# A change to a kernel

A Trainium2 kernel in raw Bass. Each change is traced through the code before it is run; then its result is given, and at the end why.

## The inputs

From the reference program:

~~~python
D_MODEL = 1024
BATCH = 1
SEQ = 512
DEPTH = 2
CHUNK = 64
Q_BLOCK = 128
NORM_EPS = 1e-6
ROPE_THETA = 500000.0
A_HEADS = 8
A_KV_HEADS = 2
A_HEAD_DIM = 64
IDX_HEADS = 4
IDX_DIM = 64
TOPK_MAX = 256
ROT_DIM = A_HEAD_DIM // 4
B_HEADS = 8
B_HEAD_DIM = 64
B_LEFT_CHUNKS = 8
B_MAX_REL = 128
C_HEADS = 4
C_HEAD_DIM = 128
C_CONV = 4
A_WIDTH = A_HEADS * A_HEAD_DIM
A_KV_WIDTH = A_KV_HEADS * A_HEAD_DIM
B_WIDTH = B_HEADS * B_HEAD_DIM
C_WIDTH = C_HEADS * C_HEAD_DIM
BRANCH_WIDTH = 512
N_BRANCH = 3
IN_SPLITS = (A_WIDTH, A_KV_WIDTH, A_KV_WIDTH, IDX_HEADS * IDX_DIM, IDX_DIM, IDX_HEADS, A_WIDTH,
             B_WIDTH, B_WIDTH, B_WIDTH, B_WIDTH,
             C_WIDTH, C_WIDTH, C_WIDTH, C_HEADS, C_HEADS, C_WIDTH, C_WIDTH,
             N_BRANCH * D_MODEL)
IN_WIDTH = sum(IN_SPLITS)
kernel_name = 'hybrid_dsa_chunkattn_mlstm_block'
_drawn_inputs = setup_inputs
def setup_inputs(seed: int = 0) -> dict:
    key = jax.random.key(seed)
    ks = jax.random.split(key, 13)
    f32 = jnp.float32
    x = jax.random.normal(ks[0], (BATCH, SEQ, D_MODEL), f32)
    norm_g = 1.0 + 0.01 * jax.random.normal(ks[1], (DEPTH, D_MODEL), f32)
    w_in = jax.random.normal(ks[2], (DEPTH, D_MODEL, IN_WIDTH), f32) * D_MODEL ** -0.5
    b_in = 0.01 * jax.random.normal(ks[3], (DEPTH, IN_WIDTH), f32)
    f_bias = jax.random.uniform(ks[4], (DEPTH, C_HEADS), f32, 3.0, 6.0)
    conv_w = jax.random.normal(ks[5], (DEPTH, C_CONV, 2 * C_WIDTH), f32) * C_CONV ** -0.5
    conv_b = 0.01 * jax.random.normal(ks[6], (DEPTH, 2 * C_WIDTH), f32)
    rel_bias = 0.1 * jax.random.normal(ks[7], (DEPTH, B_HEADS, 2 * B_MAX_REL + 1), f32)
    c_norm_w = 1.0 + 0.01 * jax.random.normal(ks[8], (DEPTH, C_WIDTH), f32)
    w_branch = jax.random.normal(ks[9], (DEPTH, N_BRANCH, BRANCH_WIDTH, D_MODEL), f32) * BRANCH_WIDTH ** -0.5
    w_out = jax.random.normal(ks[10], (DEPTH, D_MODEL, D_MODEL), f32) * D_MODEL ** -0.5
    final_g = 1.0 + 0.01 * jax.random.normal(ks[11], (D_MODEL,), f32)
    return {'x': x, 'norm_g': norm_g, 'w_in': w_in, 'b_in': b_in, 'f_bias': f_bias, 'conv_w': conv_w,
            'conv_b': conv_b, 'rel_bias': rel_bias, 'c_norm_w': c_norm_w, 'w_branch': w_branch,
            'w_out': w_out, 'final_g': final_g}
def setup_inputs(seed=0):
    import zlib
    import numpy as np
    out = dict(_drawn_inputs(seed))
    spreads = {}
    factors = {'norm_g': 4.762, 'conv_b': 8.0, 'rel_bias': 8.0, 'c_norm_w': 8.0, 'final_g': 5.656}
    for name, (base, spread) in spreads.items():
        noise = np.random.default_rng([zlib.crc32(name.encode()), seed]).standard_normal(out[name].shape)
        drawn = base * np.exp(spread * noise) if base else spread * noise
        out[name] = __import__('jax').numpy.asarray(drawn.astype(out[name].dtype))
    for name, factor in factors.items():
        out[name] = (out[name] * factor).astype(out[name].dtype)
    return out
~~~

## The kernel

This version passes the check below. Parts that the changes do not touch are left out, as marked.

~~~python
from contextlib import ExitStack
import concourse.bass as bass
from concourse import mybir
F32 = mybir.dt.float32
F32R = mybir.dt.float32r
BF16 = mybir.dt.bfloat16
ALU = mybir.AluOpType
ACT = mybir.ActivationFunctionType
P = 128
DEPTH, SEQ, D = 2, 512, 1024
NT = SEQ // P
DC = D // P
HEADS, HD = 8, 64
IDX_HEADS = 4
TOPK = 128
CH = 4
# ... lines 17 to 21 left out
U_IQ, U_IK, U_SMALL, U_AK, U_AV, U_AQ = 0, 2, 3, 4, 5, 6
U_BQ, U_BK, U_BV, U_CQ, U_CK, U_CV, U_AZ, U_BZ, U_CO, U_CZ = 10, 14, 18, 22, 26, 30, 34, 38, 42, 46
PROJ = 50
MIX = DC * 6
UNITS = PROJ + MIX + DC
U_OUT = PROJ + MIX
# ... lines 28 to 44 stand in the diff
    STACK_AT[n] = [step]
# ... lines 46 to 52 stand in the diff
        seq.append(CUT)
        if n is not None:
            seq.append(("scores", n))
        flying.append(n)
        mlstm = any(m is not None and m >= 64 for m in flying[-4:])
        for back, kind in ((1, "exp"), (2, "turn_p"), (3, "values")) if mlstm else ((2, "exp"), (3, "turn_p"), (4, "values")):
# ... lines 59 to 64 left out
    def units(a, b):
        seq.extend(("unit", u) for u in range(a, b))
    def index(t):
        for h in range(IDX_HEADS):
# ... lines 69 to 83 stand in the diff
    units(7, 8)
    seq.append(("turn_v", U_AV))
    index(1)
    work = [("topk", (t, r, r + 1)) for t in (1, 2, 3) for r in range(TOPK // 8)]
# ... lines 88 to 175 left out
def interleave(steps):
    seq, groups = [], [[]]
    for step in steps:
# ... lines 179 to 183 left out
        elif step[0] == "unit":
            groups = [g for g in groups if g]
            at = 0
            for i, g in enumerate(groups):
                to = (i + 1) * PASSES // (len(groups) + 1)
                if to > at:
                    seq.append(("passes", (step[1], at, to)))
                    at = to
                seq.extend(g)
            seq.append(("passes", (step[1], at, PASSES)))
            seq.append(step)
            groups = [[]]
# ... lines 196 to 206 stand in the diff
GROUPS = 24
ROPE, ROPES = order("rope")
STACK_HI, STACKS = order("iq_hi", "ik_hi", "ak_hi", "aq_hi", "bq_hi", "bk_hi")
STACK_LO, _ = order("iq_lo", "ik_lo", "ak_lo", "aq_lo", "bq_lo", "bk_lo")
# ... lines 211 to 221 left out
def build(nc, x_in, x_tok_in, w_full, w_mix, params_in, rel_in, gains_in, consts_in, out, x_kept):
    ctx = ExitStack()
    with ctx:
# ... lines 225 to 239 left out
        xT = at("xT", [P, DC, SEQ], F32, r0)
# ... lines 241 to 245 left out
        sel_f = at("sel_f", [P, CH * P], F32, r6)
# ... lines 247 to 250 left out
        h_hi = at("h_hi", [P, DC, SEQ], F32R, rh)
        turned = at("turned", [P, NT, D], F32, rh)
        h_lo = sb("h_lo", [P, DC, SEQ], F32R)
# ... lines 254 to 284 left out
        stage = at("stage", [P, NT, D], F32, r4)
# ... lines 286 to 288 left out
        score = at("score", [P, 2, SEQ], F32, r5 + 1152 * 4)
# ... lines 290 to 294 left out
        consts = sb("consts", [P, KCOLS])
        ones = sb("ones", [P, SEQ])
        ident_b = sb("ident_b", [P, P], BF16)
        causal_b = sb("causal_b", [P, P], BF16)
        par_next = sb("par_next", [P, PCOLS])
        par = sb("par", [P, PCOLS])
# ... lines 301 to 303 left out
        prob = sb("prob", [P, 3, SEQ])
# ... lines 305 to 308 left out
        sel_r = sb("sel_r", [P, CH * P], F32R)
        decay_r = sb("decay_r", [P, 1280], F32R)
        pad = sb("pad", [P, 2, SEQ + 4])
        z_tanh = sb("z_tanh", [P, SEQ])
        z = sb("z", [P, SEQ])
        iw_row = at("iw_row", [IDX_HEADS, SEQ], F32, cursor[0] - ROW)
        gated = sb("gated", [P, SEQ])
# ... lines 316 to 321 left out
        row_sum = sb("row_sum", [P, 8])
        row_inv = sb("row_inv", [P, 4])
        floor_t = sb("floor_t", [P, NT, CH])
        tok = sb("tok", [P, NT])
# ... lines 326 to 328 left out
        ident = consts[:, K_ID:K_ID + P]
# ... lines 330 to 336 left out
        spare = psum("spare")
        def sem(name):
            return ctx.enter_context(nc.semaphore(name))
        consts_in_s, params_in_s, rel_in_s, x_in_s, out_s = (
            [sem("ident_loaded"), sem("consts_loaded"), sem("gains_loaded"), sem("sel_loaded")], sem("params_loaded"),
            [sem("rel_loaded0"), sem("rel_loaded1")], [sem(f"x_loaded{c}") for c in range(0, DC, 2)], sem("out_stored"))
        raw_full = [sem(f"raw_full{s}") for s in range(RAW)]
        w_hi_done, split_full, acc_full = sem("w_hi_done"), sem("split_full"), sem("acc_full")
        acc_free = [sem("acc_free0"), sem("acc_free1")]
        const_ready, ones_ready, par_done = sem("const_ready"), sem("ones_ready"), sem("par_done")
        sq_ready, mean_ready, std_ready = sem("sq_ready"), sem("mean_ready"), sem("std_ready")
        hf_ready, h_hi_ready, h_even, h_odd = sem("hf_ready"), sem("h_hi_ready"), sem("h_even"), sem("h_odd")
        tok_ready, spread_ready = sem("tok_ready"), sem("spread_ready")
        spare_full, spare_free = sem("spare_full"), sem("spare_free")
        evac, roped, conv_sum, conv_tanh, conv_done = (
            sem("evac"), sem("roped"), sem("conv_sum"), sem("conv_tanh"), sem("conv_done"))
        small_ready, score_part = sem("small_ready"), sem("score_part")
        score_full, score_free = sem("score_full"), [sem("score_free0"), sem("score_free1")]
        max_ready, prob_ready = sem("max_ready"), sem("prob_ready")
        turn_full, turn_free = sem("turn_full"), [sem("turn_free0"), sem("turn_free1")]
        out_full, out_free = sem("out_full"), sem("out_free")
        z_ready, gated_ready, y_hi_ready, y_ready = sem("z_ready"), sem("gated_ready"), sem("y_hi_ready"), sem("y_ready")
        neg_abs, log_ready, rows_ready, rows_hi = sem("neg_abs"), sem("log_ready"), sem("rows_ready"), sem("rows_hi")
        decay_ready, floor_ready, ones_col = sem("decay_ready"), sem("floor_ready"), sem("ones_col")
# ... lines 361 to 372 stand in the diff
        block = ctx.enter_context(nc.Block())
        @block.sync
        def _(sp):
            def load_x(c):
                sp.dma_start(xT[:, c:c + 2, :], x_in[c * P:(c + 2) * P, :].rearrange("(c p) n -> p c n", p=P)).then_inc(x_in_s[c // 2], 16)
            def load(l, u, slot, source, nk, back=RAW):
                sp.wait_ge(split_full, l * UNITS + u + (RAW + 1 - back))
                sp.dma_start(w_raw[:, slot, 0:nk, :], source).then_inc(raw_full[slot], 16)
# ... lines 381 to 404 stand in the diff
                        sp.dma_start(x_kept, xT[:, :, :].rearrange("p c n -> p (c n)")).then_inc(x_kept_s, 16)
                    if u == 46:
                        sp.wait_ge(score_full, l * SCORE_USES + SCORE_USE[("scores", 63)] + 1)
                        if l == 0:
                            sp.dma_start(xT[:, :, :], x_in.rearrange("(c p) n -> p c n", p=P)).then_inc(x_back_s, 16)
                        else:
                            sp.dma_start(xT[:, :, :].rearrange("p c n -> p (c n)"), x_kept).then_inc(x_back_s, 16)
# ... lines 412 to 422 left out
            for t in range(NT):
                for half in range(2):
                    sp.wait_ge(post_x[half], t + 1)
                sp.dma_start(out[t * P:(t + 1) * P, :], turned[:, t, :]).then_inc(out_s, 16)
            sp.wait_ge(out_s, 16 * NT)
        @block.gpsimd
        def _(pool):
            pool.sem_inc(split_full, RAW)
            pool.sem_inc(acc_full, SLOTS)
            pool.memset(ones[:], 1.0).then_inc(ones_ready, 1)
            pool.memset(pad[:], 0.0).then_inc(ones_ready, 1)
            pool.memset(decay_r[:].bitcast(F32), 0.0).then_inc(ones_ready, 1)
            for free in (*acc_free, spare_free, *score_free, *turn_free, out_free, mix_f, mix_ready, par_done):
                pool.sem_inc(free, FREE)
            def split(l, u, slot, raw, nk):
                pool.wait_ge(w_hi_done, l * UNITS + u + 1)
                for k in range(0, nk, PIECE):
                    part = slice(k, k + PIECE)
                    last = pool.tensor_tensor(w_lo[:, slot, part, :], w_raw[:, raw, part, :], w_hi[:, slot, part, :].bitcast(F32),
                                              ALU.subtract)
                last.then_inc(split_full, 1)
            for l in range(DEPTH):
                for u in range(3):
# ... lines 446 to 452 stand in the diff
                for u in range(3 + (PROJ - 3) // RAW * RAW, PROJ):
                    split(l, u, u % SLOTS, u % RAW, DC)
                with pool.Fori(0, DC // 2) as i:
                    for b in range(12):
                        split(l, i * 12 + (PROJ + b), b % SLOTS, (PROJ + b) % RAW, DC if b % 6 < 3 else BR)
                with pool.Fori(0, DC // RAW) as i:
# ... lines 459 to 461 left out
        def _(pe):
            pe.wait_ge(ones_ready, 3)
            def product(l, u, slot, uses, hi, lo, nk, first=0, to=PASSES, per_chunk=None):
                if first == 0:
                    pe.wait_ge(w_hi_done, l * UNITS + u + 1)
                    pe.wait_ge(acc_free[slot], l * (UNITS // 2) + uses + FREE)
                for i in range(first, min(to, 3 * nk)):
                    if i == 2 * nk:
                        pe.wait_ge(split_full, l * UNITS + u + (RAW + 1))
# ... lines 471 to 477 left out
            def use_spare(l, step):
                pe.wait_ge(spare_free, l * SPARE_USES + SPARE_USE[step] + 2 + FREE)
            def norm_sum(n):
                if n == 0:
                    pe.sem_inc(spare_full, 1)
                    return
                pe.wait_ge(spare_free, n * SPARE_USES + FREE)
# ... lines 485 to 488 left out
            def norm_spread(n):
                pe.wait_ge(spread_ready, n + 1)
                pe.matmul(spare[:, :], ones[:, 0:P], turn[:, :], start=True, stop=True).then_inc(spare_full, 1)
            def turn_x(c):
                pe.wait_ge(gain_ready, c + 1)
                if c >= 4:
                    pe.wait_ge(turned_free, c - 3)
                for t in range(NT):
                    last = pe.transpose((ps_s + ps_t)[c % 4][:, t * P:(t + 1) * P], x_gain[:, c, t * P:(t + 1) * P], ident)
# ... lines 498 to 507 stand in the diff
                        product(l, n, n % 2, n // 2, h_hi if n >= XG_UNITS else xg_hi, h_lo if n >= XG_UNITS else xg_lo, DC, first, to,
                                (lambda k: pe.wait_ge(xg_ready, l * DC + k + 1)) if n == 0 else
                                (lambda k: pe.wait_ge((h_even, h_odd)[k % 2], l * (DC // 2) + k // 2 + 1)) if n == XG_UNITS else None)
                    elif kind == "norm_sum":
                        norm_sum(l)
                    elif kind == "norm_spread":
                        norm_spread(l)
                    elif kind == "turn_iw":
                        use_spare(l, step)
                        pe.wait_ge(small_ready, l + 1)
                        pe.wait_ge(consts_in_s[0], 16)
# ... lines 519 to 624 left out
                product(l, U_OUT, 0, U_OUT // 2, merged_hi, merged_lo, DC, per_chunk=
                        lambda k: pe.wait_ge(mix_ready, l * DC + (k + 1 + FREE)))
# ... lines 627 to 635 left out
        def _(act):
# ... lines 637 to 640 left out
            def high_part(l, first, uses, b, nk=DC):
                raw, slot = b % RAW, b % SLOTS
                act.wait_ge(raw_full[raw], (l * RAW_USES[raw] + uses + (b // RAW + 1)) * 16)
                act.wait_ge(acc_full, l * UNITS + first + (b + 1))
                act.activation(w_hi[:, slot, 0:nk, :], w_raw[:, raw, 0:nk, :], ACT.Copy).then_inc(w_hi_done, 1)
            act.wait_ge(ones_ready, 1)
            act.activation(tok[:, 0:1], ones[:, 0:1], ACT.Sqrt)
            act.wait_ge(consts_in_s[2], 16)
            for c in range(DC):
                if c % 2 == 0:
                    act.wait_ge(x_in_s[c // 2], 16)
                act.activation(xg_hi[:, c, :], xT[:, c, :], ACT.Copy, scale=gains[:, c:c + 1]).then_inc(xg_hi_done, 1)
# ... lines 653 to 670 stand in the diff
                    act.wait_ge(x_step, l * DC + DC)
                    act.activation(xg_hi[:, DC - 1, :], xT[:, DC - 1, :], ACT.Copy, scale=gains[:, bass.ds(l * DC + (DC - 1), 1)])\
                       .then_inc(xg_hi_done, 1)
                    high_part(l, 0, 0, 1)
                def z_tile(zn, which):
                    return ((z_tanh[:, :], z[:, :]) if zn < 8 or zn % 2 == 0 else (prob[:, 0, :], prob[:, 1, :]))[which]
                def read_sums(n):
# ... lines 678 to 680 left out
                    if U_AZ <= n < U_CO or n >= U_CZ:
# ... lines 682 to 690 left out
                        act.sem_inc(free, 1)
                        act.sem_inc(evac, 1)
                        return
                    if U_CO <= n < U_CZ:
# ... lines 695 to 697 left out
                        act.activation((z_tanh, z)[n % 2][:, :], src, ACT.Tanh, bias=half, scale=0.5).then_inc(evac, 1)
                        act.wait_ge(evac, evacs(l, n))
                        act.sem_inc(free, 1)
                        return
                    scale = 1.0
                    if n < XG_UNITS:
                        act.activation(iq[:, n, :] if n < U_IK else ik[:, :], src, ACT.Copy).then_inc(evac, 1)
                        act.wait_ge(evac, evacs(l, n))
                        act.sem_inc(free, 1)
# ... lines 707 to 709 left out
                    elif U_AQ <= n < U_BQ:
                        dst, scale, bias = aq[:, n - U_AQ, :], HD ** -0.5, par_eighth[:, n:n + 1]
                    elif U_BQ <= n < U_BK:
                        dst, scale, bias = bq[:, n - U_BQ, :], HD ** -0.5, par_eighth[:, n:n + 1]
                    elif U_BK <= n < U_BV:
                        dst = bk[:, n - U_BK, :]
                    else:
                        dst = pad[:, n % 2, 3:3 + SEQ]
                        if n == U_AV:
                            act.wait_ge(h_even, (l + 1) * (DC // 2))
                            act.wait_ge(h_odd, (l + 1) * (DC // 2))
                        elif U_CQ <= n - 2 < U_CV:
                            act.wait_ge(conv_sum, l * 8 + n - 2 - U_CQ + 1)
                        elif n - 2 >= U_BV:
                            act.wait_ge(spare_full, l * SPARE_USES + SPARE_USE[("turn_v", n - 2)] + 3)
# ... lines 725 to 747 stand in the diff
                            dst = av[:, :, :]
                        else:
                            dst = bv[:, :, (n - U_BV) * P:(n - U_BV + 1) * P] if n < U_CQ else cv[:, :, n - U_CV, 0:P]
                        act.activation(dst, spare[:, :].rearrange("p (t c) -> p t c", t=NT), ACT.Copy).then_inc(spare_free, 1)
                    elif kind == "iq_hi":
# ... lines 753 to 760 left out
                    elif kind == "ik_hi":
                        act.wait_ge(roped, l * ROPES + ROPE[("rope", U_IK)] + 1)
                        act.activation(ik_s[:, 0, :], ik[:, :], ACT.Copy).then_inc(stack_hi, 1)
                    elif kind == "ak_hi":
                        act.wait_ge(roped, l * ROPES + ROPE[("rope", U_AK)] + 1)
                        act.wait_ge(score_full, l * SCORE_USES + SCORE_USE[("index", (NT - 1, IDX_HEADS - 1))] + 1)
# ... lines 767 to 770 left out
                    elif kind == "aq_hi":
                        act.wait_ge(roped, l * ROPES + ROPES)
                        if n >= 2:
                            act.wait_ge(score_full, l * SCORE_USES + SCORE_USE[("scores", (n - 1) * HEADS - 1)] + 1)
# ... lines 775 to 792 left out
                    elif kind == "index":
                        t, h = n
                        use = SCORE_USE[step]
# ... lines 796 to 805 left out
                    elif kind == "exp":
                        branch, h, t = item(n)
                        if branch != "c":
                            act.wait_ge(max_ready, l * 64 + n + 1)
                            act.activation(prob[:, n % 3, 0:(t + 1) * P], prob[:, n % 3, 0:(t + 1) * P], ACT.Exp,
                                           bias=neg_max[:, n % 4:n % 4 + 1], scale=-1.0,
                                           accum_out=row_sum[:, n % 8:n % 8 + 1]).then_inc(prob_ready, 1)
                        else:
                            use = SCORE_USE[("scores", n)]
# ... lines 815 to 851 left out
                with act.Fori(0, DC // 2) as i:
                    for j in range(2):
# ... lines 854 to 864 left out
                        act.wait_ge(mix_f, l * DC + i * 2 + (j + 1 + FREE))
                        act.activation(merged_hi[:, bass.ds(i * 2 + j, 1), :], gated[:, :].rearrange("p (a n) -> p a n", a=1), ACT.Copy,
                                       scale=0.5).then_inc(mix_hi, 1)
# ... lines 868 to 886 left out
            act.wait_ge(mean_ready, DEPTH + 1)
            act.activation(tok[:, :], tok[:, :], ACT.Sqrt).then_inc(std_ready, 1)
            act.wait_ge(tok_ready, DEPTH + 1)
# ... lines 890 to 896 stand in the diff
            count = [0]
            def link(ins):
                count[0] += 1
# ... lines 900 to 903 left out
            dve.wait_ge(consts_in_s[2], 16)
            for c in range(DC):
# ... lines 906 to 908 left out
                dve.scalar_tensor_tensor(xg_lo[:, c, :], xT[:, c, :], gains[:, c:c + 1], xg_hi[:, c, :].bitcast(F32),
                                         ALU.mult, ALU.subtract).then_inc(xg_ready, 1)
            dve.sem_inc(x_step, DC)
# ... lines 912 to 918 stand in the diff
                dve.tensor_scalar(tok[:, :], spare[:, 0:NT] if n else row_sum[:, 0:NT], 1.0 / D, EPS, ALU.mult, ALU.add)\
                   .then_inc(mean_ready, 1)
            def norm_factor(n):
                dve.wait_ge(std_ready, n + 1)
                dve.reciprocal(tok[:, :], tok[:, :]).then_inc(tok_ready, 1)
                dve.wait_ge(tok_ready, n + 1)
            def norms(n):
                norm_mean(n)
                norm_factor(n)
                dve.tensor_tensor(turn[:, :].rearrange("p (t q) -> p t q", t=NT), ident.unsqueeze(1).broadcast_to([P, NT, P]),
                                  tok[:, :].unsqueeze(2).broadcast_to([P, NT, P]), ALU.mult).then_inc(spread_ready, 1)
                dve.sem_inc(spare_free, 1)
                dve.wait_ge(spare_full, n * SPARE_USES + 2)
            for l in range(DEPTH):
                base[0] = l * DVE_STEPS + PRE
# ... lines 934 to 953 stand in the diff
                    elif kind == "unit" and n == U_SMALL:
                        dve.wait_ge(acc_full, l * UNITS + n + (SLOTS + 1))
                        src = acc[n % 2]
                        dve.wait_ge(par_done, l * 3 + 3 + FREE)
                        dve.tensor_scalar(i_row[:, :], src[32:32 + CH, :], par[32:32 + CH, n:n + 1], None, ALU.add)
                        dve.tensor_scalar(f_row[:, :], src[64:64 + CH, :], par[64:64 + CH, n:n + 1],
# ... lines 960 to 962 left out
                        dve.sem_inc(acc_free[n % 2], 1)
                        dve.sem_inc(small_ready, 1)
                    elif kind == "turn_iw":
                        dve.wait_ge(spare_full, l * SPARE_USES + SPARE_USE[step] + 3)
                        link(dve.tensor_copy(iw[:, :, :], spare[:, 0:NT * IDX_HEADS].rearrange("p (t h) -> p t h", t=NT)))
                        dve.sem_inc(spare_free, 1)
                    elif kind == "rope":
                        dve.wait_ge(evac, evacs(l, n))
                        t = (iq[:, n, :] if n < U_IK else ik[:, :] if n == U_IK else ak[:, :] if n == U_AK else aq[:, n - U_AQ, :])
                        if n < XG_UNITS:
                            link(dve.tensor_tensor(t, t, spare[:, :], ALU.mult))
                            link(dve.tensor_scalar(t, t, par[:, n:n + 1], None, ALU.add))
                            if n == XG_UNITS - 1:
                                dve.wait_ge(consts_in_s[1], 16)
# ... lines 977 to 983 stand in the diff
                        dve.tensor_tensor(t, t, turn[:, :], ALU.add).then_inc(roped, 1)
                        dve.wait_ge(roped, l * ROPES + ROPE[step] + 1)
                    elif kind == "index":
# ... lines 987 to 993 stand in the diff
                        else:
                            dve.scalar_tensor_tensor(dst, prob[:, h % 2, 0:w], iw[:, t, h:h + 1], dst, ALU.mult, ALU.add)\
                               .then_inc(score_part, 1)
# ... lines 997 to 999 left out
                    elif kind == "iq_lo":
                        dve.wait_ge(stack_hi, l * STACKS + STACK_HI[("iq_hi", n)] + 1)
# ... lines 1002 to 1006 left out
                    elif kind == "ik_lo":
                        dve.wait_ge(stack_hi, l * STACKS + STACK_HI[("ik_hi", n)] + 1)
                        dve.tensor_tensor(ik_s[:, 1, :], ik[:, :], ik_s[:, 0, :].bitcast(F32), ALU.subtract).then_inc(stack_ready, 1)
# ... lines 1010 to 1024 left out
                    elif kind == "bq_lo":
                        dve.wait_ge(stack_hi, l * STACKS + STACK_HI[("bq_hi", n)] + 1)
                        p, q = (0, HD) if n % 2 == 0 else (HD, 0)
                        dve.tensor_tensor(bq_s[n % 2][q:q + HD, :], bq[p:p + HD, n // 2, :], bq_s[n % 2][p:p + HD, :].bitcast(F32),
                                          ALU.subtract).then_inc(stack_ready, 1)
                    elif kind == "bk_lo":
                        dve.wait_ge(stack_hi, l * STACKS + STACK_HI[("bk_hi", n)] + 1)
                        p = n % 2 * HD
                        for o in (0, HD):
                            last = dve.tensor_tensor(bk_s[n % 2][1][o:o + HD, :], bk[p:p + HD, n // 2, :],
                                                     bk_s[n % 2][0][p:p + HD, :].bitcast(F32), ALU.subtract)
                        last.then_inc(stack_ready, 1)
                    elif kind == "topk":
# ... lines 1038 to 1046 stand in the diff
                                                   0.5 * (TAKEN + INADMISSIBLE), NEG, ALU.is_gt, ALU.mult))
                    elif kind == "conv":
                        n, part = n
                        dve.wait_ge(evac, evacs(l, U_CQ + n))
                        x = pad[:, n % 2, :]
# ... lines 1052 to 1059 left out
                    elif kind == "conv_gate":
                        dve.wait_ge(conv_tanh, l * 8 + n + 1)
                        dst = cq[:, n, :] if n < CH else ck[:, n - CH, :]
                        dve.scalar_tensor_tensor(dst, z_tanh[:, :], 1.0, turn[:, :], ALU.add, ALU.mult).then_inc(conv_done, 1)
                        dve.wait_ge(conv_done, l * 8 + n + 1)
                    elif kind == "scores":
                        branch, h, t = item(n)
                        use = SCORE_USE[step]
# ... lines 1068 to 1087 stand in the diff
                            dve.wait_ge(turn_full, l * ITEMS + n + 1)
                            dve.wait_ge(prob_ready, l * ITEMS + n + 1)
                            dve.wait_ge(out_full, l * ITEMS + n - 1)
                            w = (t + 1) * P
                            dve.scalar_tensor_tensor(prob_t[:, n % 2, 0:w], ps_t[n % 2][:, 0:w], 0.25 * P ** -0.5, prob[:, n % 3, 0:w],
# ... lines 1093 to 1103 stand in the diff
                            dst = (att["a"][:, t, (h - 3) * HD:(h + 1) * HD].rearrange("p (g d) -> p g d", g=4) if branch == "a"
                                   else att["b"][:, :, h * HD:(h + 1) * HD])
                            dve.tensor_tensor(dst, ps_o[:, 0:4 * HD].rearrange("p (g d) -> p g d", g=4),
                                              row_inv[:, :].unsqueeze(2).broadcast_to([P, 4, HD]), ALU.mult).then_inc(out_free, 1)
                        else:
# ... lines 1109 to 1114 left out
                            dve.tensor_tensor(att["c"][:, t - 1:t + 1, h * P:(h + 1) * P], pair[:, :, 0:P],
                                              inv.broadcast_to([P, 2, P]), ALU.mult).then_inc(out_free, 1)
                    elif kind in ("z_a", "z_b", "z_c"):
# ... lines 1118 to 1122 left out
                        dve.wait_ge(spare_full, l * SPARE_USES + SPARE_USE[step] + 3)
                        dve.scalar_tensor_tensor(gated[:, :], zt, half, spare[:, :], ALU.mult, ALU.mult).then_inc(gated_ready, 1)
                        dve.wait_ge(gated_ready, l * 12 + zn + 1)
                        dve.sem_inc(spare_free, 1)
                    elif kind == "y_split":
                        dve.wait_ge(y_hi_ready, l * 12 + n + 1)
                        dve.tensor_tensor((ya_lo, yb_lo, yc_lo)[n // BR][:, n % BR, :], gated[:, :],
                                          (ya_hi, yb_hi, yc_hi)[n // BR][:, n % BR, :].bitcast(F32), ALU.subtract).then_inc(y_ready, 1)
# ... lines 1131 to 1137 left out
                    elif kind == "rows":
# ... lines 1139 to 1146 left out
                        if s == NT - 1:
                            dve.sem_inc(rows_ready, 1)
                            dve.memset(cv[:, :, :, P:P + 1], 1.0).then_inc(ones_col, 1)
                    elif kind == "turn_c":
                        dve.wait_ge(spare_full, l * SPARE_USES + SPARE_USE[step] + 3)
                        link(dve.tensor_copy(source_t[:, :, :], spare[:, 0:NT * CH].rearrange("p (t h) -> p t h", t=NT)))
                        link(dve.tensor_copy(floor_t[:, :, :], spare[:, NT * CH:2 * NT * CH].rearrange("p (t h) -> p t h", t=NT)))
                        dve.sem_inc(spare_free, 1)
# ... lines 1155 to 1157 left out
                    elif kind == "out_gate":
                        dve.wait_ge(spare_full, l * SPARE_USES + SPARE_USE[step] + 3)
                        y = att["c"][:, :, n * P:(n + 1) * P]
                        dve.scalar_tensor_tensor(y, spare[:, :].rearrange("p (t q) -> p t q", t=NT), 1.0, y, ALU.add, ALU.mult)\
                           .then_inc(og_used, 1)
                        dve.wait_ge(og_used, l * CH + n + 1)
# ... lines 1164 to 1170 stand in the diff
                        dve.wait_ge(dev_ready, l + 1)
                        link(dve.reciprocal(dev[:, :, :], dev[:, :, :]))
                        for h in range(CH):
                            for t in range(NT):
# ... lines 1175 to 1179 left out
                with dve.Fori(0, DC) as j:
                    for b in range(3):
                        dve.wait_ge(acc_full, l * UNITS + j * 6 + (PROJ + 3 + b + SLOTS + 1))
                        dve.wait_ge(gate_ready, l * 24 + j * 3 + (b + 1))
                        if b == 0:
                            dve.wait_ge(mix_ready, l * DC + j + FREE)
# ... lines 1186 to 1188 left out
                        dve.sem_inc(acc_free[(3 + b) % 2], 1)
                        if b == 1:
                            dve.tensor_tensor(gated[:, :], gated[:, :], z[:, :], ALU.add).then_inc(chain_mix, 1)
                            dve.wait_ge(chain_mix, l * (4 * DC) + j * 4 + 3)
                    dve.tensor_tensor(gated[:, :], gated[:, :], z[:, :], ALU.add).then_inc(mix_f, 1)
                    dve.wait_ge(mix_hi, l * DC + j + 1)
                    dve.scalar_tensor_tensor(merged_lo[:, bass.ds(j, 1), :], gated[:, :].rearrange("p (a n) -> p a n", a=1), 0.5,
                                             merged_hi[:, bass.ds(j, 1), :].bitcast(F32), ALU.mult, ALU.subtract).then_inc(mix_ready, 1)
# ... lines 1197 to 1224 left out
def kernel(**inputs):
# ... lines 1226 to 1247 left out
    def unit(m, c):
# ... lines 1249 to 1263 left out
    consts = np.zeros((P, K_SEL + CH * P), f32)
# ... lines 1265 to 1289 left out
~~~

## The check

Each version is built for the chip and then run in the instruction-level simulator with its race detector on. The run must end, and the outputs must be finite and agree with the reference within bounds. A version can fail by a data race, a semaphore race, a deadlock, NaN or inf, wrong values, a read of memory that it has not written, or a refusal by the build. The simulator fills memory that was never written with NaN and refuses most reads of bytes that still belong to an earlier tile.

## Change 1, to the kernel above

~~~diff
--- before.py
+++ after.py
@@ -28,17 +28,17 @@
 PASSES = 3 * DC
 XG_UNITS = 3
 FREE = 1
-LATE = 5 * P
+LATE = 7 * P
 SLOTS = 2
 RAW = 4
 PIECE = 2
 RAW_USES = [(UNITS - s + RAW - 1) // RAW for s in range(RAW)]
 C_GATE, C_NORM, C_CONVB, C_CONVW, C_CNORM, C_FBIAS, PCOLS = PROJ, 74, 82, 90, 122, 126, 128
 K_ID, K_CHUNK, K_CAUSAL, K_COS, K_SIN, KCOLS, K_SEL = 0, 128, 256, 384, 896, 1408, 1408
-SPREAD = 18
-INDEX_AT = {12: 2, 14: 3}
+SPREAD = 12
+INDEX_AT = {11: 2, 15: 3}
 CUT = ("cut", None)
-ROUNDS = {8: 4, 9: 4, 10: 4, 11: 4, 12: 2, 13: 2, 14: 2, 15: 2, 16: 2}
+ROUNDS = {8: 2, 9: 2, 10: 2, 11: 2, 12: 2, 13: 4, 14: 4, 15: 4, 16: 4}
 STACK_AT = {}
 for n, step in ((2, ("aq_hi", 1)), (4, ("aq_lo", 1)), (9, ("aq_hi", 2)), (11, ("aq_lo", 2)), (17, ("aq_hi", 3)), (19, ("aq_lo", 3)),
                 (25, ("bq_hi", 0)), (26, ("bk_hi", 0)), (27, ("bq_lo", 0)), (28, ("bk_lo", 0))):
@@ -46,7 +46,7 @@
 for h in range(1, HEADS):
     for n, kind in ((28, "bq_hi"), (29, "bk_hi"), (29, "bq_lo"), (30, "bk_lo")):
         STACK_AT.setdefault(n + 4 * h, []).append((kind, h))
-def schedule():
+def schedule(l):
     seq = []
     flying = []
     def push(n):
@@ -69,15 +69,22 @@
             seq.extend((CUT, ("index", (t, h))))
     def topk(t, a=0, b=TOPK // 8):
         seq.append(("topk", (t, a, b)))
-    seq.extend((("passes", (0, 0, 2 * DC - 2)), ("norm_sum", 0), ("passes", (0, 2 * DC - 2, PASSES)), ("unit", 0)))
-    seq.extend((("passes", (1, 0, SPREAD)), ("norm_spread", 0), ("passes", (1, SPREAD, PASSES)), ("unit", 1)))
-    seq.extend(("h", c) for c in range(6))
-    seq.extend((("passes", (2, 0, PASSES)), ("unit", 2)))
-    seq.extend(("h", c) for c in range(6, DC))
+    if l == 0:
+        seq.extend((("passes", (0, 0, PASSES)), ("read", 0), ("squares", 0), ("high", 2), ("passes", (1, 0, PASSES)), ("norm_sum", 0), ("unit", 1)))
+        seq.extend((("passes", (2, 0, SPREAD)), ("norm_spread", 0), ("passes", (2, SPREAD, PASSES))))
+        seq.extend(("h", c) for c in range(DC))
+        seq.append(("unit", 2))
+    else:
+        seq.extend((("passes", (0, 0, 2 * DC - 2)), ("norm_sum", 0), ("passes", (0, 2 * DC - 2, PASSES)), ("unit", 0)))
+        seq.extend((("passes", (1, 0, 2)), ("norm_spread", 0), ("passes", (1, 2, PASSES))))
+        seq.extend(("h", c) for c in range(6))
+        seq.append(("unit", 1))
+        seq.extend(("h", c) for c in range(6, DC))
+        seq.extend((("passes", (2, 0, PASSES)), ("unit", 2)))
     seq.extend((("passes", (3, 0, PASSES)), ("unit", 3)))
     seq.extend(("rope", u) for u in range(XG_UNITS))
     units(4, 6)
-    seq.append(("iq_hi", 0))
+    seq.extend([("iq_hi", 0)] if l else [("fixed", 0), ("iq_hi", 0)])
     units(6, 7)
     seq.append(("turn_iw", 0))
     seq.extend((("iq_hi", 1), ("ik_hi", 0), ("iq_lo", 0), ("iq_lo", 1), ("ik_lo", 0)))
@@ -196,11 +203,18 @@
         else:
             groups[-1].append(step)
     return seq + [step for g in groups for step in g]
-SEQUENCE = schedule()
+SEQUENCES = [schedule(l) for l in range(DEPTH)]
+SEQUENCE = SEQUENCES[-1]
 def order(*kinds):
     steps = [s for s in SEQUENCE if s[0] in kinds]
     return {s: n for n, s in enumerate(steps)}, len(steps)
 SCORE_USE, SCORE_USES = order("index", "scores")
+SCORE_STEPS = sorted(SCORE_USE, key=SCORE_USE.get)
+def by_mask(step):
+    return step[0] == "scores" and step[1] < 64
+def freed(l, use):
+    own = [u for u in range(use % 2, SCORE_USES, 2) if not by_mask(SCORE_STEPS[u])]
+    return l * len(own) + sum(u <= use for u in own)
 SPARE_USE, SPARE_USES = order("turn_iw", "turn_v", "z_a", "z_b", "z_c", "turn_c", "out_gate")
 SPARE_USES += 2
 ITEMS = 80
@@ -361,12 +375,15 @@
         og_used, var_ready, dev_ready, normed = sem("og_used"), sem("var_ready"), sem("dev_ready"), sem("normed")
         gate_ready, mix_f, mix_hi, mix_ready = sem("gate_ready"), sem("mix_f"), sem("mix_hi"), sem("mix_ready")
         x_step, xg_hi_done, xg_ready = sem("x_step"), sem("xg_hi_done"), sem("xg_ready")
-        x_tok_s, sums_ready = sem("x_tok_loaded"), sem("sums_ready")
+        x_tok_s = [sem(f"x_tok_loaded{t}") for t in range(NT)]
+        sums_ready = sem("sums_ready")
+        sums_done = sem("sums_done")
         gain_ready, turned_full, turned_free = sem("gain_ready"), sem("turned_full"), sem("turned_free")
         post_x = [sem("post_x0"), sem("post_x1")]
         chain, chain_mix, chain_out = sem("chain"), sem("chain_mix"), sem("chain_out")
         x_kept_s, x_back_s = sem("x_kept"), sem("x_back")
         stack_hi, stack_ready = sem("stack_hi"), sem("stack_ready")
+        h_full = [pad[:, 0, 3:3 + SEQ], pad[:, 1, 3:3 + SEQ], gated[:, :], z_tanh[:, :]]
         held = {"pe": sem("pe_held"), "dve": sem("dve_held"), "pool": sem("pool_held")}
         def hold(eng, name):
             eng.sem_inc(held[name], 1)
@@ -381,24 +398,33 @@
             def full(n):
                 return w_full[bass.ds(n, 1), :, :].rearrange("a p (k c) -> (a p) k c", c=P)
             for l in range(DEPTH):
+                def load_params():
+                    sp.wait_ge(par_done, l * 3 + FREE)
+                    sp.dma_start(par_next[:], params_in[bass.ds(l, 1), :, :].rearrange("a p c -> (a p) c")).then_inc(params_in_s, 16)
+                def load_tokens(t):
+                    sp.dma_start(stage[:, t, :], x_tok_in[t * P:(t + 1) * P, :]).then_inc(x_tok_s[t], 16)
                 if l == 0:
                     sp.dma_start(gains[:], gains_in).then_inc(consts_in_s[2], 16)
                     load_x(0)
                     load(l, 0, 0, full(0), DC, back=2)
                     for c in range(2, DC, 2):
                         load_x(c)
+                    load(l, 1, 1, full(1), DC, back=2)
+                    load_tokens(0)
+                    load_tokens(1)
+                    load_tokens(2)
                     sp.dma_start(ident, consts_in[:, K_ID:K_ID + P]).then_inc(consts_in_s[0], 16)
-                    load(l, 1, 1, full(1), DC, back=2)
-                    sp.dma_start(stage[:, :, :], x_tok_in.rearrange("(t p) d -> p t d", p=P)).then_inc(x_tok_s, 16)
-                sp.wait_ge(par_done, l * 3 + FREE)
-                sp.dma_start(par_next[:], params_in[bass.ds(l, 1), :, :].rearrange("a p c -> (a p) c")).then_inc(params_in_s, 16)
-                if l == 0:
+                    load_params()
+                    load(l, 2, 2, full(2), DC)
+                    load_tokens(3)
+                    load(l, 3, 3, full(3), DC)
                     sp.dma_start(consts[:, P:KCOLS], consts_in[:, P:KCOLS]).then_inc(consts_in_s[1], 16)
                     sp.dma_start(sel_f[:, :], consts_in[:, K_SEL:K_SEL + CH * P]).then_inc(consts_in_s[3], 16)
                 else:
+                    load_params()
                     for u in range(2):
                         load(l, u, u, full(l * 82 + u), DC, back=2)
-                for u in range(2, PROJ):
+                for u in range(RAW if l == 0 else 2, PROJ):
                     load(l, u, u % RAW, full(l * 82 + u), DC)
                     if u == RAW + 1 and l > 0:
                         sp.wait_ge(x_step, l * DC + DC)
@@ -446,7 +472,7 @@
                     split(l, u, u % SLOTS, u, DC)
                 for c in range(1, DC, 2):
                     pool.wait_ge(h_hi_ready, l * DC + c + 1)
-                    pool.tensor_tensor(h_lo[:, c, :], pad[:, 1, 3:3 + SEQ], h_hi[:, c, :].bitcast(F32), ALU.subtract).then_inc(h_odd, 1)
+                    pool.tensor_tensor(h_lo[:, c, :], h_full[c % 4], h_hi[:, c, :].bitcast(F32), ALU.subtract).then_inc(h_odd, 1)
                 with pool.Fori(0, (PROJ - 3) // RAW) as i:
                     for b in range(3, RAW + 3):
                         split(l, i * RAW + b, b % SLOTS, b % RAW, DC)
@@ -498,10 +524,14 @@
                 last.then_inc(turned_full, 1)
             def scores_bank(l, step):
                 use = SCORE_USE[step]
-                pe.wait_ge(score_free[use % 2], l * (SCORE_USES // 2) + use // 2 + FREE)
+                was, of = (use - 2, l) if use >= 2 else (use - 2 + SCORE_USES, l - 1)
+                if of >= 0 and by_mask(SCORE_STEPS[was]):
+                    pe.wait_ge(max_ready, of * 64 + SCORE_STEPS[was][1] + 1)
+                elif of >= 0:
+                    pe.wait_ge(score_free[use % 2], freed(of, was) + FREE)
                 return ps_s[use % 2]
             for l in range(DEPTH):
-                for kind, n in SEQUENCE:
+                for kind, n in SEQUENCES[l]:
                     step = (kind, n)
                     if kind == "passes":
                         n, first, to = n
@@ -653,18 +683,6 @@
                 if c == 1:
                     high_part(0, 0, 0, 0)
             high_part(0, 0, 0, 1)
-            act.wait_ge(x_tok_s, 16)
-            for t in range(NT):
-                if t:
-                    act.wait_ge(sums_ready, t)
-                act.activation(prob[:, 0:2, :].rearrange("p a n -> p (a n)"), stage[:, t, :], ACT.Square,
-                               accum_out=row_sum[:, t:t + 1]).then_inc(sums_ready, 1)
-            act.wait_ge(consts_in_s[0], 16)
-            act.wait_ge(consts_in_s[1], 16)
-            act.activation(ident_b[:, :], ident, ACT.Copy).then_inc(const_ready, 1)
-            act.activation(causal_b[:, :], consts[:, K_CAUSAL:K_CAUSAL + P], ACT.Copy).then_inc(const_ready, 1)
-            act.wait_ge(consts_in_s[3], 16)
-            act.activation(sel_r[:, :], sel_f[:, :], ACT.Copy).then_inc(const_ready, 1)
             for l in range(DEPTH):
                 if l > 0:
                     high_part(l, 0, 0, 0)
@@ -725,23 +743,41 @@
                     act.activation(dst, src, ACT.Identity, bias=bias, scale=scale).then_inc(evac, 1)
                     act.wait_ge(evac, evacs(l, n))
                     act.sem_inc(free, 1)
-                for kind, n in SEQUENCE:
+                for kind, n in SEQUENCES[l]:
                     step = (kind, n)
                     if kind == "unit":
                         if n != U_SMALL:
                             read_sums(n)
                         high_part(l, 0, 0, n + 2)
+                    elif kind == "read":
+                        read_sums(n)
+                    elif kind == "high":
+                        high_part(l, 0, 0, n)
                     elif kind == "norm_sum":
-                        act.wait_ge(params_in_s, l * 16 + 16)
                         act.wait_ge(mean_ready, l + 1)
                         act.activation(tok[:, :], tok[:, :], ACT.Sqrt).then_inc(std_ready, 1)
+                        act.wait_ge(params_in_s, l * 16 + 16)
                         act.activation(par[:, :], par_next[:, :], ACT.Copy).then_inc(par_done, 1)
                         act.activation(par_half[:, :], par_next[:, :], ACT.Copy, scale=0.5).then_inc(par_done, 1)
                         act.activation(par_eighth[:, :], par_next[:, :], ACT.Copy, scale=HD ** -0.5).then_inc(par_done, 1)
                         act.wait_ge(par_done, l * 3 + 3 + FREE)
+                    elif kind == "squares":
+                        for t in range(2):
+                            act.wait_ge(x_tok_s[t], 16)
+                            if t:
+                                act.wait_ge(sums_ready, 1)
+                            act.activation(prob[:, 0:2, :].rearrange("p a n -> p (a n)"), stage[:, t, :], ACT.Square,
+                                           accum_out=row_sum[:, t:t + 1]).then_inc(sums_ready, 1)
+                    elif kind == "fixed":
+                        act.wait_ge(consts_in_s[0], 16)
+                        act.wait_ge(consts_in_s[1], 16)
+                        act.activation(ident_b[:, :], ident, ACT.Copy).then_inc(const_ready, 1)
+                        act.activation(causal_b[:, :], consts[:, K_CAUSAL:K_CAUSAL + P], ACT.Copy).then_inc(const_ready, 1)
+                        act.wait_ge(consts_in_s[3], 16)
+                        act.activation(sel_r[:, :], sel_f[:, :], ACT.Copy).then_inc(const_ready, 1)
                     elif kind == "h":
                         act.wait_ge(hf_ready, l * DC + n + 1)
-                        act.activation(h_hi[:, n, :], pad[:, n % 2, 3:3 + SEQ], ACT.Copy).then_inc(h_hi_ready, 1)
+                        act.activation(h_hi[:, n, :], h_full[n % 4], ACT.Copy).then_inc(h_hi_ready, 1)
                     elif kind == "turn_v":
                         act.wait_ge(spare_full, l * SPARE_USES + SPARE_USE[step] + 3)
                         if n == U_AV:
@@ -890,7 +926,6 @@
             act.wait_ge(turned_free, DC - 1)
             act.wait_ge(turned_full, DC)
             for t in range(NT):
-                act.activation(turned[:, t, LATE:D - P], turned[:, t, LATE:D - P], ACT.Copy, scale=tok[:, t:t + 1])
                 act.activation(turned[:, t, D - P:D], ps_t[1][:, t * P:(t + 1) * P], ACT.Copy, scale=tok[:, t:t + 1]).then_inc(post_x[1], 1)
         @block.vector
         def _(dve):
@@ -912,7 +947,14 @@
             PRE = 0
             def norm_mean(n):
                 if n == 0:
-                    dve.wait_ge(sums_ready, NT)
+                    for t in (2, 3):
+                        dve.wait_ge(x_tok_s[t], 16)
+                        if t == 3:
+                            dve.wait_ge(sums_done, 1)
+                        dve.tensor_tensor_reduce(out=score[:, :, :].rearrange("p a n -> p (a n)"), in0=stage[:, t, :], in1=stage[:, t, :], scale=1.0, scalar=0.0,
+                                                 op0=ALU.mult, op1=ALU.add, accum_out=row_sum[:, t:t + 1]).then_inc(sums_done, 1)
+                    dve.wait_ge(sums_done, 2)
+                    dve.wait_ge(sums_ready, 2)
                     dve.wait_ge(consts_in_s[0], 16)
                 else:
                     dve.wait_ge(spare_full, n * SPARE_USES + 1)
@@ -934,20 +976,20 @@
                 count[0] = 0
                 def h_lo_part(c):
                     dve.wait_ge(h_hi_ready, l * DC + c + 1)
-                    dve.tensor_tensor(h_lo[:, c, :], pad[:, 0, 3:3 + SEQ], h_hi[:, c, :].bitcast(F32), ALU.subtract).then_inc(h_even, 1)
+                    dve.tensor_tensor(h_lo[:, c, :], h_full[c % 4], h_hi[:, c, :].bitcast(F32), ALU.subtract).then_inc(h_even, 1)
                 if l > 0:
                     dve.wait_ge(xg_hi_done, l * DC + DC)
                     dve.scalar_tensor_tensor(xg_lo[:, DC - 1, :], xT[:, DC - 1, :], gains[:, bass.ds(l * DC + (DC - 1), 1)],
                                              xg_hi[:, DC - 1, :].bitcast(F32), ALU.mult, ALU.subtract).then_inc(xg_ready, 1)
-                for kind, n in SEQUENCE:
+                for kind, n in SEQUENCES[l]:
                     step = (kind, n)
                     if kind == "norm_sum":
                         norms(l)
                         dve.wait_ge(par_done, l * 3 + 1 + FREE)
                     elif kind == "h":
-                        if n >= 2:
-                            dve.wait_ge((h_even, h_odd)[n % 2], l * (DC // 2) + n // 2)
-                        dve.scalar_tensor_tensor(pad[:, n % 2, 3:3 + SEQ], xT[:, n, :], par[:, C_NORM + n:C_NORM + n + 1], spare[:, :],
+                        if n >= 4:
+                            dve.wait_ge((h_even, h_odd)[n % 2], l * (DC // 2) + n // 2 - 1)
+                        dve.scalar_tensor_tensor(h_full[n % 4], xT[:, n, :], par[:, C_NORM + n:C_NORM + n + 1], spare[:, :],
                                                  ALU.mult, ALU.mult).then_inc(hf_ready, 1)
                         if n % 2:
                             h_lo_part(n - 1)
@@ -977,7 +1019,6 @@
                                 dve.wait_ge(hf_ready, l * DC + DC)
                                 dve.sem_inc(spare_free, 1)
                         swap = [i + 8 if i < 8 else i - 8 if i < 16 else i for i in range(32)]
-                        hold(dve, "dve")
                         link(dve.stream_shuffle(turn[:, :], t, swap))
                         link(dve.tensor_tensor(turn[:, :], turn[:, :], sin, ALU.mult))
                         link(dve.tensor_tensor(t, t, cos, ALU.mult))
@@ -987,7 +1028,7 @@
                         t, h = n
                         use = SCORE_USE[step]
                         w = (t + 1) * P
-                        dve.wait_ge(score_free[use % 2], l * (SCORE_USES // 2) + use // 2 + 1 + FREE)
+                        dve.wait_ge(score_free[use % 2], freed(l, use) + FREE)
                         dst = score[:, t % 2, 0:w]
                         if h == 0:
                             dve.tensor_scalar(dst, prob[:, h % 2, 0:w], iw[:, t, h:h + 1], None, ALU.mult).then_inc(score_part, 1)
@@ -1038,9 +1079,7 @@
                         t, a, b = n
                         s = score[:, t % 2, 0:(t + 1) * P]
                         for _ in range(a, b):
-                            hold(dve, "dve")
                             link(dve.max(top8[:, :], s))
-                            hold(dve, "dve")
                             link(dve.match_replace(s, top8[:, :], s, TAKEN))
                         if b == TOPK // 8:
                             link(dve.tensor_scalar(key_mask[:, MASK_AT[t]:MASK_AT[t] + (t + 1) * P], s,
@@ -1068,20 +1107,15 @@
                         w = (t + 1) * P
                         if branch != "c":
                             dve.wait_ge(score_full, l * SCORE_USES + use + 1)
-                            if n >= 3:
-                                dve.wait_ge(turn_full, l * ITEMS + n - 2)
                             if branch == "b":
                                 if t == 0:
                                     dve.wait_ge(rel_in_s[h % 2], l * 64 + 16 * (h // 2 + 1))
                                 mask = rel[:, h % 2, SEQ - w:SEQ]
                             else:
                                 mask = key_mask[:, MASK_AT[t]:MASK_AT[t] + w] if t else consts[:, K_CHUNK:K_CHUNK + P]
-                            hold(dve, "dve")
                             dve.tensor_tensor_reduce(out=prob[:, n % 3, 0:w], in0=ps_s[use % 2][:, 0:w], in1=mask, scale=-1.0,
                                                      scalar=3.0e38, op0=ALU.add, op1=ALU.min,
                                                      accum_out=neg_max[:, n % 4:n % 4 + 1]).then_inc(max_ready, 1)
-                            dve.wait_ge(max_ready, l * 64 + n + 1)
-                            dve.sem_inc(score_free[use % 2], 1)
                     elif kind == "turn_p":
                         branch, h, t = item(n)
                         if branch == "c":
@@ -1093,11 +1127,10 @@
                                                      ALU.mult, ALU.mult).then_inc(turn_free[n % 2], 1)
                     elif kind == "values":
                         branch, h, t = item(n)
-                        dve.wait_ge(out_full, l * ITEMS + n + 1)
                         g, place, size = group(n)
                         if place < size - 1:
                             continue
-                        dve.wait_ge(out_free, l * GROUPS + g + FREE)
+                        dve.wait_ge(out_full, l * ITEMS + n + 1)
                         if branch != "c":
                             o = n % 8 - 3
                             link(dve.reciprocal(row_inv[:, :], row_sum[:, o:o + 4]))
@@ -1164,7 +1197,6 @@
                         dve.sem_inc(spare_free, 1)
                         for t in range(NT):
                             link(dve.bn_stats(stats[:, t, :], y[:, t, :]))
-                            hold(dve, "dve")
                             link(dve.bn_aggr(moments[:, t, n, :], stats[:, t, :]))
                     elif kind == "deviation":
                         dve.tensor_scalar(dev[:, :, :], moments[:, :, :, 1], 4.0 * EPS, None, ALU.add).then_inc(var_ready, 1)
~~~

### Trace

1. Hunks in order.
- LATE, SPREAD, INDEX_AT, ROUNDS: constants for the output tail, layer-0 passes, index and top-k placement.
- `schedule(l)`: a sequence per layer; layer 0 gains "read", "squares", "high", "fixed".
- `SEQUENCES`, `by_mask`, `freed`: new counting for `score_free`.
- Semaphores: `x_tok_s` per token tile, `sums_done`; `h_full`, four buffers over `pad`, `gated`, `z_tanh`.
- SP: load order. Pool: odd `h_lo` reads `h_full[c % 4]`.
- PE: `scores_bank` waits `max_ready` or `score_free`.
- ACT: squares and constant copies move into the loop; parameter wait moves; one scaling line goes.
- DVE: two squares by `tensor_tensor_reduce`; h ring of four; holds removed; waits on `turn_full`, `max_ready`, `out_full`, `out_free` removed.

2. Can layer 0's head deadlock? ACT: read 0, squares, high 2, norm_sum, unit 1 (read 1, high 3), h 0 to 7, unit 2 (read 2, high 4). PE: passes 0, passes 1, norm_sum, 12 passes of 2, norm_spread, the rest, passes 3.
- High parts 0 and 1 are made before the loop, so passes 0 and 1 run. High 2 wants `acc_full` 3: SLOTS = 2 plus unit 0. High 3 wants 4: unit 1 supplies it.
- Passes 2 want `acc_free[0]`, given by read 0. Passes 3 want `acc_free[1]` and high 3, both in ACT's unit 1.
- Norm_spread needs `spread_ready`, from DVE after ACT's square root. That root needs DVE's mean, and the mean needs two ACT squares, which precede it.
No cycle, and every high part is made once.

3. Do the loads arrive? `split_full` starts at 4. Loads 0 and 1 with back=2 want 3 and 4; load 2 wants 3, load 3 wants 4; load 4 wants 5, from split 0. `par_done` starts at FREE, so `load_params` passes at once. The later loop begins at RAW for layer 0, so units 2 and 3 load once. Each token tile has its own semaphore, so a wait for 16 means that tile has landed, the condition which the Trainium skill's DMA page sets.

4. Are the squares right? ACT writes `row_sum` columns 0 and 1, DVE columns 2 and 3. DVE's form `op0=ALU.mult, op1=ALU.add, scale=1.0, scalar=0.0` sums x·x; both inputs are SBUF, on the same partitions, 1024 elements against 2·512 of `score`. The second waits `sums_done` 1 before rewriting the scratch; the mean waits `sums_done` 2 and `sums_ready` 2. Whether `score` or `iq[:, 0, :]` (now written by read 0 before the last read of `stage`) overlaps `stage` depends on r1, r4 and r5, whose lines are left out. No printed line shows an overlap.

5. Do the constants arrive before use? "fixed" stands directly before `iq_hi` 0 on ACT and keeps all three input waits. `turn_iw` on PE waits `consts_in_s[0]` itself; DVE's rope waits `consts_in_s[1]`. Users of `const_ready` are left out, as is what lies at r6 beside `sel_f`. The square root needs no parameters, and `par_next` is still read after `params_in_s`.

6. Does the four-slot h ring race? h 0 to 3 need no slot wait within a layer. h 4 waits `h_even` 1 (c=0 subtracted), h 5 `h_odd` 1 (c=1), h 6 `h_even` 2, h 7 `h_odd` 2 (c=3). Each subtraction waited for `h_hi_ready`, so ACT's read is finished too. Pool reaches its odd chunks after splits 0 to 2, and split 2 needs high 2, which precedes the h steps on ACT in both layers.
Who used `gated` and `z_tanh` before layer 1's h? The merge reads `gated` on ACT, and DVE waits `mix_hi`; DVE also waits `xg_hi_done` at the layer's start, after ACT's layer-0 work. Who writes them next? `z_tanh` is written by ACT for conv or tanh, after unit 5 waits for all of `h_even` and `h_odd`. `gated` holds even chunks, read by DVE and ACT only, and DVE has waited for both. `iw_row` aliases `z`, the row allocated before it, not `gated`. The ring is ordered.

7. Layer 1's head: the spread moves to pass 2 of unit 1. Norm_sum on ACT and DVE precedes it, and ACT makes high 2 in unit 0 before h 0, so Pool is not stuck. h 6 and h 7 now come before passes 2; the buffer `h_lo` has its own allocation, while what shares memory with `h_hi` beyond `turned` is left out.

8. Does `freed` count right? There are 12 index uses (t = 1 to 3, four heads) and 80 scores: 92, so parity continues across layers. Items below 64 no longer increment `score_free`. For a non-mask use u, `freed` gives l times the non-mask uses of that parity plus those at or before u; DVE's index wait uses the same. For use 0 of layer 1, `was` = 90 in layer 0. For a mask predecessor PE waits `max_ready >= of * 64 + n + 1`, incremented in DVE order when that bank's read is complete. The PSUM collision rule is kept: PE rewrites a bank only after its reader. The increment for branch c is left out, but the count needs one per use, as the old formula did.

9. Does losing `turn_full >= l * ITEMS + n - 2` expose `prob[:, n % 3]`? Slot n%3 was item n−3, read by ACT and then by PE's transpose. The lag depends on left-out lines 59 to 64. `flying[-4:]` matched with `(4, "values")` points at `flying[-back]`, so push n−1 contains turn_p n−3, ahead of scores n on PE. DVE still waits `score_full` for n. The Trainium skill's TensorE page says matmuls complete in program order, and a transpose is a matmul with a mode, so that read is finished. It had waited for exp n−3, so `neg_max` slot n%4, used by exp n−4, is free too. For n = 0 to 2, earlier prob users are index steps, which DVE itself read.

10. Removed `max_ready` wait on DVE: the users of `neg_max` and `prob` wait on it elsewhere. Removed waits in "values": DVE still waits `out_full` of the group's last item, which covers four exps' `row_sum`. Does `row_inv` get overwritten while still read? The group's first PE write to the single `ps_o` must follow the previous group's `out_free`; that PE wait is left out. With it, DVE's `out_full` wait for the next group puts the reader's completion ahead of the overwrite. `row_sum[n % 8]` is rewritten by exp n only after `max_ready` n, and DVE did the group's linked reciprocal earlier (n=8: values 3 precedes scores 8).

11. Holds: each removed one sits between linked operations or before a wait-covered read. `match_replace` needs `top8` from `link(dve.max(...))`, `bn_aggr` needs `stats` from a linked `bn_stats`; link's wait is in left-out lines, and its count of steps is unchanged.

12. Top-k order: rounds over units 8 to 16 are 2·5+4·4 = 26, the old total. t=1's 16 rounds end in unit 14, before index 3 at 15 reuses score slot 1; t=2 starts in unit 14, after index 2 at 11. `ak_hi` waits for the last index score; its position is left out, and it must stay after 15.

13. LATE = 896 = D − P makes the removed ACT range empty. DVE's use of LATE is left out; if it covers `0:LATE`, columns are complete.

14. Weighing: no fault is established. The riskiest new access is DVE's write of `prob[:, n % 3]` without its own transpose wait, closed by `dve.wait_ge(score_full, l * SCORE_USES + use + 1)` with PE order. Residual risk is a race from unseen aliases of `stage`, `score` and `sel_f`, or the unseen tail. The forecast is that it passes.

Verdict before the run: it passes the check (chance of passing: 77 in 100).

### Result

The version failed with a data race.

~~~text
RaceCondition: Single-core race (core 0)
READ(consts_98) without proper synchronization with prior op WRITE(consts_98) that updates consts_loaded to 16, but this READ only waited on consts_loaded >= 0. The prior op is SDMA packets on HWDGE queue of SP (qSPDynamicHW) engines 0,1,2,3,4,5,6,7,8,9,10,11,12,13,14,15 (#15 on engine 0).
Prior Instruction I-154 :  SP DMACopy out=[dt.float32@consts_98_set+128:[[1408, 128], [1, 1280]]] in=[dt.float32@consts_set+128:[[1920, 128], [1, 1280]]] queue=qSPDynamicHW mode=Copy oob_is_err=True cce_op=AluOpType.bypass single_packet=False ant_dge_precooked=True  update:S[consts_loaded]+=16
Current Instruction I-10031 : DVE TensorTensor wait:S[chain]>=4 out=[dt.float32@turn_109_set:[[512, 128], [1, 512]]] in=[dt.float32@turn_109_set:[[512, 128], [1, 512]], dt.float32@consts_98_set+896:[[1408, 128], [1, 512]]] op=AluOpType.mult  update:S[chain]++1
~~~

## Trying a fix

The message names a DVE TensorTensor that reads `consts` from column 896, `K_SIN`, while its input and output are `turn`: the `sin` multiply of a "rope" step. SP's DMA of `consts[:, P:KCOLS]` adds 16 to `consts_in_s[1]` ("consts_loaded"), and DVE had waited for 0 of it. The ropes run 0, 1, 2, but the printed wait stands under `if n == XG_UNITS - 1:`, so ropes 0 and 1 read first. Step 5 took that wait to cover every rope. Before, ACT waited ahead of its loop, and each `evac` passed that order to DVE; the change moved this wait to "fixed", after unit 5. A repair must order DVE behind the DMA before rope 0's first table read. DVE's own wait does so and leaves "fixed" late. The printed PE and DVE reads of `ident` keep waits of their own.

~~~diff
--- before.py
+++ after.py
@@ -1015,6 +1015,7 @@
                             link(dve.tensor_tensor(t, t, spare[:, :], ALU.mult))
                             link(dve.tensor_scalar(t, t, par[:, n:n + 1], None, ALU.add))
+                            if n == 0:
+                                dve.wait_ge(consts_in_s[1], 16)
                             if n == XG_UNITS - 1:
-                                dve.wait_ge(consts_in_s[1], 16)
                                 dve.wait_ge(hf_ready, l * DC + DC)
                                 dve.sem_inc(spare_free, 1)
~~~

Rope 0 now waits for all 16 before its `sin` and `cos` reads, and later DVE reads of `consts` follow in queue. SP's load needs only `split_full` 4 and `par_done` 1, both given at the start, so no cycle forms and no count changes. The first fault may hide others: a left-out user of the copies made in "fixed", memory shared with `sel_f`, or the new `score_free` count. These are unseen, so a pass is likely but not sure. Chance of passing: 77 in 100.

The patched version passed the check.

The run confirms that a DVE wait at rope 0 orders the constants load before the table reads; the race is gone and no second fault shows, though the patched version was not run on a chip. The patch cures the fault. It holds rope 0 just ahead of its shuffle, which reads no table, so only that shuffle waits more than the fault requires, and it keeps "fixed" late. Restoring ACT's wait before its loop would also order it, but would undo part of the move.

## Why change 1 failed

The deciding rule is the one on the Trainium skill's DMA page: only the full 16 of a DMA's semaphore means that its data has landed. An engine may hold that order at second hand, through another engine's increment made after its own wait. That protected ropes 0 and 1 before the change. A chip would have had no other order in the failing version either and could multiply by old bytes; whether its timing shows that is not run.

The trace in hindsight. Step 5 quoted DVE's wait without the condition above it. Running n = 0 by hand shows `evac`, the `spare` product, the bias, the shuffle and then the `sin` product, with no constants wait at all. The removed ACT block should have been listed with the readers that it covered indirectly. Step 5 checked that "fixed" precedes `iq_hi` 0, but not that it follows the ropes. Step 3 was right that loads arrive, yet it checked waits only for weights, parameters and tokens. The closing forecast ranked the `prob` write as the riskiest access; the patched version passes with that write unchanged. Step 9 is also wrong for `n = 2`: the index steps read only `prob[:, h % 2]`, so slot 2 has no index step as its earlier user. This did not cause the failure, and the removed `turn_full` wait never covered that item, because it stood under `if n >= 3:`.

To carry over. When a wait for a DMA is moved later on one engine, list every reader on other engines that was ordered only through that engine's later increments. For each, run the first loop trip and check that a wait of its own, or an increment made after the moved wait, still comes before the read.
